# A change to a kernel

A Trainium2 kernel in Tile for eight cores. Each change is traced through the code before it is run; then its result is given, and at the end why.

## The inputs

From the reference program:

~~~python
D_MODEL = 1024
BATCH = 1
SEQ = 1024
DEPTH = 2
GRID_W = 64
CTX_LEN = 256
N_FOURIER_GROUPS = 4
FOURIER_GROUP_DIM = D_MODEL // 8
FOURIER_WIDTH = N_FOURIER_GROUPS * FOURIER_GROUP_DIM
N_SGU_HEADS = 4
SGU_HEAD_DIM = D_MODEL // 8
SGU_WIDTH = N_SGU_HEADS * SGU_HEAD_DIM
CHUNK = 128
EVEN_IN_WIDTH = FOURIER_WIDTH + 2 * SGU_WIDTH
EVEN_OUT_WIDTH = FOURIER_WIDTH + SGU_WIDTH
NA_HEADS = 16
NA_HEAD_DIM = D_MODEL // NA_HEADS
WIN_H = 8
WIN_W = 16
D_FF = 2816
CONV_W = 3
N_MOD = 6
EPS = 1e-6
NEG_INF = -1e30
N_EVEN = (DEPTH + 1) // 2
N_ODD = DEPTH // 2
kernel_name = "hybrid_fourier_sgu_natten_dit"
_drawn_inputs = setup_float32
def setup_float32(seed: int = 0) -> dict:
    key = jax.random.key(0)
    ks = jax.random.split(key, 24)
    nrm = jax.random.normal
    D = D_MODEL
    return {
        "x": nrm(ks[0], (BATCH, SEQ, D), jnp.float32),
        "c": nrm(ks[1], (BATCH, D), jnp.float32),
        "ctx": nrm(ks[2], (BATCH, CTX_LEN, D), jnp.float32),
        "c_ctx": nrm(ks[3], (D,), jnp.float32),
        "norm1_g": 1.0 + 0.1 * nrm(ks[4], (DEPTH, D), jnp.float32),
        "norm2_g": 1.0 + 0.1 * nrm(ks[5], (DEPTH, D), jnp.float32),
        "ada_w": 0.5 * D ** -0.5 * nrm(ks[6], (DEPTH, D, N_MOD * D), jnp.float32),
        "ada_b": 0.02 * nrm(ks[7], (DEPTH, N_MOD * D), jnp.float32),
        "even_w_in": D ** -0.5 * nrm(ks[8], (N_EVEN, D, EVEN_IN_WIDTH), jnp.float32),
        "even_w_s": CHUNK ** -0.5 * nrm(ks[9], (N_EVEN, N_SGU_HEADS, CHUNK, CHUNK), jnp.float32),
        "even_b_s": 1.0 + 0.1 * nrm(ks[10], (N_EVEN, N_SGU_HEADS, CHUNK), jnp.float32),
        "even_w_out": EVEN_OUT_WIDTH ** -0.5 * nrm(ks[11], (N_EVEN, EVEN_OUT_WIDTH, D), jnp.float32),
        "odd_w_qkv": D ** -0.5 * nrm(ks[12], (N_ODD, D, 3 * D), jnp.float32),
        "odd_q_g": 1.0 + 0.1 * nrm(ks[13], (N_ODD, NA_HEAD_DIM), jnp.float32),
        "odd_k_g": 1.0 + 0.1 * nrm(ks[14], (N_ODD, NA_HEAD_DIM), jnp.float32),
        "odd_rpb": 0.1 * nrm(ks[15], (N_ODD, NA_HEADS, 2 * WIN_H - 1, 2 * WIN_W - 1), jnp.float32),
        "odd_w_o": D ** -0.5 * nrm(ks[16], (N_ODD, D, D), jnp.float32),
        "ffn_w_up": D ** -0.5 * nrm(ks[17], (DEPTH, D, 2 * D_FF), jnp.float32),
        "ffn_conv_w": CONV_W ** -0.5 * nrm(ks[18], (DEPTH, CONV_W, D_FF), jnp.float32),
        "ffn_conv_b": 0.02 * nrm(ks[19], (DEPTH, D_FF), jnp.float32),
        "ffn_w_down": D_FF ** -0.5 * nrm(ks[20], (DEPTH, D_FF, D), jnp.float32),
    }
def setup_float32(seed=0):
    import zlib
    import numpy as np
    out = dict(_drawn_inputs(seed))
    spreads = {}
    factors = {'ctx': 2.769,
     'even_b_s': 3.456,
     'odd_q_g': 8.0,
     'odd_k_g': 8.0,
     'odd_rpb': 29.066,
     'ffn_conv_b': 8.0}
    for name, (base, spread) in spreads.items():
        noise = np.random.default_rng([zlib.crc32(name.encode()), seed]).standard_normal(out[name].shape)
        drawn = base * np.exp(spread * noise) if base else spread * noise
        out[name] = __import__('jax').numpy.asarray(drawn.astype(out[name].dtype))
    for name, factor in factors.items():
        out[name] = (out[name] * factor).astype(out[name].dtype)
    return out
def setup_inputs():
    return {k: jnp.asarray(v).astype(jnp.bfloat16) for k, v in setup_float32(0).items()}
~~~

## The kernel

This version passes the check below. Parts that the changes do not touch are left out, as marked.

~~~python
import math
from contextlib import ExitStack
import ml_dtypes
import numpy as np
import concourse.bass as bass
from concourse import mybir
from concourse.kernels.custom_comms.operand import DstId, remote_transfer
from concourse.libnrt import (
    PhysicalAddress,
    get_dma_mask_from_physical,
    logical_to_physical_core_id,
)
BF = mybir.dt.bfloat16
F32 = mybir.dt.float32
AF = mybir.ActivationFunctionType
ALU = mybir.AluOpType
AX = mybir.AxisListType
ALL = ("core_a", "core_b", "hbm")
PAIR = ("core_a", "core_b")
G8 = [list(range(8))]
EPS = 1e-6
NEG = -1e30
def input_shard_spec():
    return {
        "even_w_s": (None, PAIR, None, None),
        "even_b_s": (None, PAIR, None),
        "odd_rpb": (None, ALL, None, None),
        "ffn_conv_w": (None, None, "hbm"),
        "ffn_conv_b": (None, "hbm"),
        "ffn_w_down": (None, "hbm", None),
    }
OFFB = [0, 8, 24, 32]
ROW0 = [0, 4]
def host_tables():
# ... lines 35 to 72 left out
    for R in range(2):
# ... lines 74 to 84 left out
    return t
def phys_of(arm, r):
    return logical_to_physical_core_id(arm.logical - arm.logical % 8 + r, arm.node_id_4 & 1, trn_type="TRN2")
def kernel(tc, ins, outs):
    nc = tc.nc
    T = {k: nc.inline_tensor(v, name="tbl_" + k) for k, v in host_tables().items()}
    with (
        tc.sbuf_pool(name="sb", bufs=1) as sb,
        tc.sbuf_pool(name="wk", bufs=2) as wk,
        tc.psum_pool(name="ps", bufs=1) as pp,
        tc.tile_pool(name="dr", bufs=1, space=bass.MemoryType.DRAM) as dr,
    ):
        with tc.manual_schedule(engines={mybir.EngineType.Activation}):
            body(tc, nc, ins, outs, T, sb, wk, pp, dr)
def body(tc, nc, ins, outs, T, sb, wk, pp, dr):
    def big(name):
        return pp.tile([128, 1024], F32, name=name, tag="big", bufs=3)
    def sm(name, dt=F32):
        return pp.tile([128, 512 if dt == F32 else 1024], dt, name=name, tag="sm", bufs=2)
    cur = [None]
    def tl(shape, dt, name, **kw):
        return cur[0].tile(shape, dt, name=name, **kw)
    def tp(shape, dt, name, **kw):
        return sb.tile(shape, dt, name=name, **kw)
    def after(inst, gate, sync=True):
        if gate is not None:
            c = mybir.DependencyClass.Sync if sync else mybir.DependencyClass.NoSync
            tc.add_manual_dep(inst.ins, gate.ins.name, mybir.DependencyInfo(c, mybir.DependencyReason.DATA), reason="order of loads")
        return inst
    mm = nc.tensor.matmul
    pid = nc.sync.partition_id()
# ... lines 116 to 121 left out
    rs0 = tp([128, 8, 162], BF, "rs0")
    xT = tp([128, 8, 164], F32, "xT", tag="xT")
    e0 = [None, tp([128, 8, 12], F32, "e0_1")]
# ... lines 125 to 132 left out
    shared = [e0s, e0r, rFl, rFc, rGl, rGc, hpar0, rv0]
# ... lines 134 to 138 left out
    ident = tp([128, 128], BF, "ident")
    nc.scalar.dma_start(out=vC[0:8, :], in_=ins["c"][0].rearrange("(k p) -> k p", p=128))
    nc.scalar.dma_start(out=vC[8:16, :], in_=ins["c_ctx"][:].rearrange("(k p) -> k p", p=128))
    nc.scalar.dma_start(out=ident[:], in_=T["ident"][:, :])
    def load_ada(i, gate=None):
        src = ins["ada_w"][i].rearrange("(k p) n -> p k n", p=128)
        ts = tp([128, 8, 256], BF, f"adas{i}", tag="adas")
        tr = tp([128, 8, 512], BF, f"adar{i}", tag="adar")
        def do_s(gate=None):
            after(nc.sync.dma_start(out=ts[:], in_=src[:, :, bass.ds(pid * 256, 256)]), gate)
        def do_r(gate=None):
            for h in range(2):
                after(nc.sync.dma_start(out=tr[:, 4 * h:4 * h + 4, :], in_=src[:, 4 * h:4 * h + 4, bass.ds(pid * 512 + 2048, 512)]), gate)
        return (ts, tr), do_s, do_r
# ... lines 153 to 180 left out
    nc.sync.dma_start(out=masks[:], in_=T["masks"][bass.ds(pid, 1), :, :].rearrange("a p n -> (a p) n"))
    def load_sq(name, src, ks, t=None, gate=None):
        if t is None:
            t = tp([128, 8, 1024], BF, name, tag="wsq")
        s = src.rearrange("(k p) n -> p k n", p=128)
        for k in ks:
            after(nc.sync.dma_start(out=t[:, k:k + 2, :], in_=s[:, k:k + 2, :]), gate)
        return t
# ... lines 189 to 192 left out
    for r0, src in ((0, ins["ctx"][0][bass.ds((pid * 32 + 255) % 256, 1), :]), (1, ins["ctx"][0][bass.ds(pid * 32, 32), :]), (33, ins["ctx"][0][bass.ds((pid * 32 + 32) % 256, 1), :]),
                    (34, ins["x"][0][bass.ds((pid * 128 + 1023) % 1024, 1), :]), (35, ins["x"][0][bass.ds((pid * 128 + 128) % 1024, 1), :])):
# ... lines 195 to 207 left out
    scr1 = dr.tile([30, 128], BF, name="scr1")
    nc.sync.dma_start(out=scr1[:], in_=zp[:])
    scr2 = dr.tile([128, 736], BF, name="scr2")
# ... lines 211 to 219 left out
    def wup_tile(i, j0):
        pool, tag, bufs = (sb, "wupa", 2) if j0 < 4 else (wupb[0], "wupb", 4)
        return pool.tile([128, 8, 2, 256], BF, name=f"wup{i}_{j0}", tag=tag, bufs=bufs)
    def load_up(i, j0, gate=None):
        s = ins["ffn_w_up"][i].rearrange("(k p) n -> p k n", p=128)
        n = min(2, 11 - j0) * 128
        t = wup_tile(i, j0)
        for gv in range(2):
            after(nc.sync.dma_start(out=t[:, :, gv, 0:n], in_=s[:, :, bass.ds(par * 1408 + gv * 2816 + j0 * 128, n)]), gate)
        return t
    def load_dn(i, gate=None):
        dn = tp([128, 11, 1024], BF, f"wdn{i}", tag="wdn")
        s = ins["ffn_w_down"][i].rearrange("(j p) n -> p j n", p=128)
        for j0, j1 in ((0, 3), (3, 6), (6, 9), (9, 11)):
            after(nc.sync.dma_start(out=dn[:, j0:j1, :], in_=s[:, j0:j1, :]), gate)
        return dn
    ones = tp([128, 128], BF, "ones")
# ... lines 237 to 242 left out
    front.enter_context(tc.manual_schedule(engines={mybir.EngineType.PE, mybir.EngineType.DVE}))
# ... lines 244 to 252 left out
    cctx = ExitStack()
    cc = cctx.enter_context(tc.collective(replica_groups=G8, shared_outs=[b[:] for b in shared], sems=9))
    sems = list(cc.sems)
    def pair_send(sem, dst, src):
        for arm in tc.SwitchCoreId([mybir.EngineType.Pool], n=128):
            me = arm.logical % 8
            ps, pd = phys_of(arm, me), phys_of(arm, me ^ 1)
            pa = PhysicalAddress.from_phys(pd)
            cc.remote_dma_fused([
                remote_transfer(
                    dst_ids=[DstId(rid=pa.rid, pnc=pa.pnc)],
                    dma_engine_mask=get_dma_mask_from_physical(ps, pd),
                    remote_sem=sem.sem, src=src, dst=dst,
                )
            ])
    def exch(dst, src):
        sem = sems.pop()
        pair_send(sem, dst, src)
        cc.wait_inc(sem, 16, acquire=[dst])
    def bcast(dst, src):
        sem = sems.pop()
        inc = cc.remote_dma_broadcast_einops(dst, src, remote_sem=sem, repeat="R p f -> S p R f")
        return cc.wait_inc(sem, inc, acquire=[dst])
    def a2a(dst, src):
        sem = sems.pop()
        inc = cc.remote_dma_broadcast_einops(dst, src, remote_sem=sem, rearrange="R p S f -> S p R f")
        return cc.wait_inc(sem, inc, acquire=[dst])
    mods = [tp([128, 2, 48], F32, f"mod{i}") for i in range(2)]
    As = [[tp([128, 2, 8], F32, f"A{i}_{n}") for n in range(2)] for i in range(2)]
    def warm(p, t, n):
        for _ in range(n):
            mm(p[:, 0:512], lhsT=ones[:], rhs=t[:, 0, 0:512] if t.shape[2] >= 512 else t[:, 0:2, :].rearrange("p a b -> p (a b)"), start=True, stop=True)
    def ada_mm(i, part, mloc, o):
        nm, base = (2, 0) if part == 0 else (4, 2)
        p = sm(f"pada{i}{part}")
        for m in range(nm):
            for k in range(8):
                mm(p[:, 2 * m:2 * m + 2], lhsT=adaw[i][part][:, k, m * 128:(m + 1) * 128], rhs=svec[:, k, :], start=(k == 0), stop=(k == 7))
        nc.scalar.copy(mloc[:, o:o + nm, :], p[:, 0:2 * nm].rearrange("p (m v) -> p m v", v=2))
    def ada_put(i, part, e):
        nm, base = (2, 0) if part == 0 else (4, 16)
        b = vec0[:, 32 + 48 * i + base:32 + 48 * i + base + 8 * nm].rearrange("p (r m) -> p r m", r=8)
        for v in range(2):
            o = mods[i][:, v, base:base + 8 * nm].rearrange("p (r m) -> p r m", r=8)
            nc.vector.tensor_tensor(o, e.rearrange("p r (m v) -> p r m v", v=2)[:, :, :, v], b, op=ALU.add)
    def ada_A(i, n):
        a = As[i][n]
        sc = mods[i][:, :, 8 + 24 * n:16 + 24 * n]
        g = vec0[:, 16 * n + 8 * i:8 + 16 * n + 8 * i]
        nc.vector.tensor_scalar(a[:], sc, 1.0, None, op0=ALU.add)
        return nc.vector.tensor_tensor(a[:], a[:], g.unsqueeze(1).to_broadcast([128, 2, 8]), op=ALU.mult)
    def sh(i, n, v):
        return mods[i][:, v, 24 * n:24 * n + 8]
    def gate(i, n, v):
        return mods[i][:, v, 16 + 24 * n:24 + 24 * n]
    mls = tl([128, 2, 2], F32, "mls")
# ... lines 309 to 312 left out
    junk = [wk.tile([128, 1024], BF, name="junk", tag="qrr") for _ in range(2)]
    def rows_pow(a, b):
        nc.gpsimd.tensor_scalar(rst[:, a:b], ss[:, a:b], EPS, None, op0=ALU.add)
        nc.gpsimd.tensor_tensor(rst[:, a:b], rst[:, a:b], mhalf[:, a:b], op=ALU.pow)
    def rows_norm(i):
        nc.vector.tensor_scalar(xhf[:, i, :], xhf[:, i, :], rst[:, i:i + 1], None, op0=ALU.mult)
    def row_sq(i):
        if i % 2:
            nc.vector.scalar_tensor_tensor(junk[1][:], xhf[:, i, :], 1.0 / 1024, xhf[:, i, :], op0=ALU.mult, op1=ALU.mult, accum_out=ss[:, i:i + 1])
        else:
            nc.scalar.activation(junk[0][:], xhf[:, i, :], AF.Square, scale=1.0 / 32, accum_out=ss[:, i:i + 1])
    for i in range(5):
        row_sq(i)
    with tc.manual_schedule(engines={mybir.EngineType.Pool}):
# ... lines 327 to 343 left out
    def x_trans(k):
        p = ptx[k] = sm("ptx", BF)
        for i in range(5):
            nc.tensor.transpose(p[:, i * 128:(i + 1) * 128], xhf[:, i, k * 128:(k + 1) * 128], ident[:])
    def x_evac(k):
        p = ptx[k]
        for a, b, v in ((0, 512, 0), (512, 640, 1)):
            if k % 2:
                nc.scalar.activation(hT[:, k, a:b], p[:, a:b], AF.Identity, scale=A0[0][:, v, k:k + 1], bias=sh(0, 0, v)[:, k:k + 1])
            else:
                nc.vector.tensor_scalar(hT[:, k, a:b], p[:, a:b], A0[0][:, v, k:k + 1], sh(0, 0, v)[:, k:k + 1], op0=ALU.mult, op1=ALU.add)
    def in_fm(p, i, k):
        for a, b in ((0, 512), (512, 640)):
            mm(p[:, a:b], lhsT=win[:, k, i, :], rhs=hT[:, k, a:b], start=(k == 0), stop=(k == 7))
    def in_rows(k):
        for i in range(5):
            mm(pv[:, i * 128:(i + 1) * 128], lhsT=hT[:, k, i * 128:(i + 1) * 128], rhs=win[:, k, 2, :], start=(k == 0 and i % 4 == 0), stop=(k == 7), skip_group_check=True)
    x_trans(0)
    x_trans(1)
# ... lines 363 to 368 left out
    nc.vector.tensor_copy(fT[:, 0:512], pf[:, 0:512])
    nc.scalar.copy(fT[:, 512:640], pf[:, 512:640])
    fcs = tl([128, 5, 256], BF, "fcs")
    def ch_dft(i0, eng):
        p = sm("pdc")
        n = min(2, 5 - i0)
        for i in range(i0, i0 + n):
            mm(p[:, (i - i0) * 256:(i - i0 + 1) * 256], lhsT=fT[:, i * 128:(i + 1) * 128], rhs=cs128[:], start=True, stop=True)
        eng(fcs[:, i0:i0 + n, :], p[:, 0:n * 256].rearrange("p (a b) -> p a b", b=256))
    wsT = tl([128, 128], BF, "wsT")
    p = sm("pws", BF)
    nc.tensor.transpose(p[:, 0:128], ws[:], ident[:])
    nc.scalar.copy(wsT[:], p[:, 0:128])
    for k in range(3):
        in_rows(k)
    ch_dft(0, nc.vector.tensor_copy)
    ch_dft(2, nc.scalar.copy)
    for k in range(3, 6):
        in_rows(k)
# ... lines 388 to 396 left out
    vr = tl([128, 5], F32, "vr")
    nc.vector.tensor_scalar(vss[:], vss[:], 1.0 / 128, EPS, op0=ALU.mult, op1=ALU.add)
    nc.gpsimd.tensor_tensor(vr[:], vss[:], mhalf[:], op=ALU.pow)
    pF = big("pF")
    for q in range(2):
        for i in range(4):
            mm(pF[:, q * 512:q * 512 + 512], lhsT=fcs[:, i, q * 128:(q + 1) * 128], rhs=dftl[:, i, q, :], start=(i == 0), stop=(i == 3))
    pFc = sm("pFc")
    for q in range(2):
        mm(pFc[:, 0:256], lhsT=fcs[:, 4, q * 128:(q + 1) * 128], rhs=dftc[:, q, :], start=(q == 0), stop=(q == 1))
# ... lines 407 to 414 left out
    S_ = tl([128, 512], F32, "S_")
    nc.scalar.copy(S_[:], pF[:, 512:1024])
    nc.vector.tensor_tensor(Fl[:, 0:4, 1:129], pF[:, 0:512].rearrange("p (s w) -> p s w", w=128), S_[:].rearrange("p (s w) -> p s w", w=128), op=ALU.add)
    def rev(t, start, dims):
        a = t[:, 0:512]
        return bass.AP(a.tensor, a.offset + start, [list(a.ap[0])] + dims)
    nc.vector.tensor_tensor(Fl[:, 4, 2:129], rev(pF, 511, [[-1, 127]]), rev(S_, 511, [[-1, 127]]), op=ALU.subtract)
    nc.vector.tensor_tensor(Fl[:, 5:8, 1:129], rev(pF, 384, [[-128, 3], [-1, 128]]), rev(S_, 384, [[-128, 3], [-1, 128]]), op=ALU.subtract)
    nc.scalar.copy(Fl[:, 4, 1:2], pFc[:, 256:257])
    nc.scalar.copy(Fc[:, :, 1:33], pFc[:, 0:256].rearrange("p (s w) -> p s w", w=32))
    for t, w in ((Fl, 128), (Fc, 32)):
        nc.gpsimd.tensor_copy(t[:, 1:8, 0:1], t[:, 0:7, w:w + 1])
# ... lines 427 to 434 left out
    nc.vector.tensor_tensor(vc[:], vg[:], vr[:].unsqueeze(2).to_broadcast([128, 5, 128]), op=ALU.mult)
    pS = big("pS")
    for i in range(5):
        mm(pS[:, i * 128:(i + 1) * 128], lhsT=vc[:, i, :], rhs=wsT[:], start=True, stop=True)
    sg = tl([128, 5, 128], F32, "sg")
    nc.vector.tensor_tensor(sg[:], pS[:, 0:640].rearrange("p (a b) -> p a b", b=128), bsb[:].unsqueeze(1).to_broadcast([128, 5, 128]), op=ALU.add)
    mlr = tl([128, 4, 2], F32, "mlr")
    ada_mm(0, 1, mlr, 0)
    bcast(e0r[:], mlr[:].rearrange("p m v -> p (m v)"))
    p = sm("pxo", BF)
    for k in range(8):
        nc.tensor.transpose(p[:, k * 128:(k + 1) * 128], xo[:, k * 128:(k + 1) * 128], ident[:])
    nc.scalar.copy(xT[:, :, 1:129], p[:].rearrange("p (k n) -> p k n", n=128))
    p = sm("pxc", BF)
    for k in range(8):
        nc.tensor.transpose(p[:, k * 36:(k + 1) * 36], xc[:, k * 128:(k + 1) * 128], ident[0:36, 0:36])
    pk_ = p[:, 0:288].rearrange("p (k n) -> p k n", n=36)
    nc.scalar.copy(xT[:, :, 130:164], pk_[:, :, 0:34])
    nc.scalar.copy(xT[:, :, 0:1], pk_[:, :, 34:35])
    nc.scalar.copy(xT[:, :, 129:130], pk_[:, :, 35:36])
    p = sm("pv1", BF)
    nc.tensor.transpose(p[:, 0:24], v1[:, :], ident[0:24, 0:24])
    nc.tensor.transpose(p[:, 32:98], v2[:, :], ident[0:66, 0:66])
    nc.scalar.copy(vec1[:], p[:, 0:24])
    nc.scalar.copy(vec2[:], p[:, 32:98])
    for t, w, i0, base in ((Gl, 128, 0, 0), (Gc, 32, 4, 512)):
        n = 4 * w
# ... lines 462 to 470 left out
    def fold(o, rl, rc):
        vl = rl[:].rearrange("p (g e) f -> p g e f", e=2)
        vcx = rc[:].rearrange("p (g e) f -> p g e f", e=2)
        nc.vector.tensor_tensor(aT[:, o:o + 4, 0:130], vl[:, :, 0, :], vl[:, :, 1, :], op=ALU.add)
        return nc.vector.tensor_tensor(aT[:, o:o + 4, 130:164], vcx[:, :, 0, :], vcx[:, :, 1, :], op=ALU.add)
    aT_done = fold(0, rFl, rFc)
    ada_put(0, 1, e0r[:])
    ada_A(0, 1)
    def fm_stats(sq, W, nm, outs_, col=False):
        p = sm("pst" + nm)
        for k in range(8):
            mm(p[:, 0:W], lhsT=ones[:], rhs=sq[:, k, :], start=(k == 0), stop=(k == 7))
        if col:
            for k in range(8):
                mm(p[:, W:W + 1], lhsT=sq[:, k, 0:128], rhs=ones[:, 0:1], start=(k == 0), stop=(k == 7))
            W += 1
        lv = wk.tile([128, 164], F32, name="lv", tag="lv", bufs=1)
        nc.scalar.activation(lv[:, 0:W], p[:, 0:W], AF.Ln, bias=epst[:], scale=1.0 / 1024)
        for dst, a, b in outs_:
            done = nc.scalar.activation(dst, lv[:, a:b], AF.Exp, scale=-0.5)
        return done
    def halo_fix(dst, nsh, k0, k1, cols):
        for c, mc, v in cols:
            nc.vector.scalar_tensor_tensor(dst[:, k0:k1, c], dst[:, k0:k1, c], masks[:, mc:mc + 1], nsh[:, v, mc - 2, k0:k1], op0=ALU.mult, op1=ALU.add)
    def make_nsh(i, nm):
        nsh = tp([128, 2, 2, 8], F32, nm)
        for v in range(2):
            for e in range(2):
                nc.gpsimd.tensor_scalar(nsh[:, v, e, :], sh(i, 1, v), masks[:, 20 + e:21 + e], -1.0, op0=ALU.mult, op1=ALU.mult)
        return nsh
    def proj_res(i, w, a, W, segs, x, h, hp, rv, nsh, cols, nm, nwarm, between=None):
        nv = len(segs)
        sq = tl([128, 8, W], BF, "sq" + nm, tag="sq")
        for v in range(nv):
            nc.gpsimd.tensor_copy(h[:, :, W + v], sh(i, 1, v))
        P = [sm("py" + nm), sm("py" + nm), big("py" + nm), big("py" + nm)]
        def half(m0, ks):
            p = P[m0 // 2]
            for m in (m0, m0 + 1):
                c = (m - m0) * W
                for k in ks:
                    mm(p[:, c:c + W], lhsT=w[:, k, m * 128:(m + 1) * 128], rhs=a[:, k, :], start=(k == 0 and m == m0), stop=(k == 7), skip_group_check=True)
        wt = big("warm" + nm)
        warm(wt, w, nwarm)
        for m0 in range(0, 8, 2):
            half(m0, range(4))
        if between:
            between()
        for m0 in range(0, 8, 2):
            half(m0, range(4, 8))
        for m0 in range(0, 8, 2):
            p = P[m0 // 2]
            for m in (m0, m0 + 1):
                c = (m - m0) * W
                for s0, s1, v, _ in segs:
                    nc.vector.scalar_tensor_tensor(x[:, m, s0:s1], p[:, c + s0:c + s1], gate(i, 0, v)[:, m:m + 1], x[:, m, s0:s1], op0=ALU.mult, op1=ALU.add)
                    nc.scalar.activation(h[:, m, s0:s1], x[:, m, s0:s1], AF.Identity, scale=As[i][1][:, v, m:m + 1])
                nc.gpsimd.tensor_tensor(sq[:, m, :], x[:, m, :], x[:, m, :], op=ALU.mult)
            if m0 in (2, 6):
                halo_fix(h, nsh, m0 - 2, m0 + 2, cols)
                f = lambda t: t[:, m0 - 2:m0 + 2, :].rearrange("p a b -> p (a b)")
                exch(f(hp), f(h))
        fm_stats(sq, W, nm, [(rv[:, 0, :], 0, W)])
        for c, mc, v in cols:
            nc.vector.tensor_scalar(rv[:, 0, c:c + 1], rv[:, 0, c:c + 1], masks[:, mc:mc + 1], masks[:, mc + 18:mc + 19], op0=ALU.mult, op1=ALU.add)
        exch(rv[:, 1, :], rv[:, 0, :])
    seg0 = [(0, 130, 0, 0), (130, 164, 1, 130)]
    x1 = xT
    wup0 = [load_up(0, j0, aT_done) for j0 in (0, 2)]
    adaw[1], ada1_s, ada1_r = load_ada(1)
    proj_res(0, wout, aT, 164, seg0, x1, hown0, hpar0, rv0, make_nsh(0, "nsh0"), [(0, 2, 0), (129, 3, 0), (130, 2, 1), (163, 3, 1)], "a", 4, between=lambda: fold(4, rGl, rGc))
    front.close()
    nc.scalar.preload_act_table_set("silu_and_others")
    cctx.close()
    s1a.close()
    wupb = [None]
    s1b = ExitStack()
    wb = ExitStack()
    wupb[0] = wb.enter_context(tc.sbuf_pool(name="wupb", bufs=1, reuse_waits="tile"))
    s2a = wb.enter_context(tc.sbuf_pool(name="s2a", bufs=1, reuse_waits="tile"))
    hall = [s2a.tile([128, 8, 2, 160], BF, name=f"hall{i}", tag=f"hall{i}") for i in range(4)]
    rvall = s2a.tile([128, 8, 161], F32, name="rvall")
    xbr = s2a.tile([128, 8, 16], F32, name="xbr")
    rO = s2a.tile([128, 8, 130], BF, name="rO")
    hpar1 = s2a.tile([128, 8, 131], BF, name="hpar1")
    rv1 = s2a.tile([128, 2, 130], F32, name="rv1")
    rs1 = s2a.tile([128, 1024], BF, name="rs1")
    PC = [(0, 512), (512, 768), (768, 1024)]
    obuf = [dr.tile([8, 128, b - a], BF, name=f"obuf{a}") for a, b in PC]
    shared = [e0[1], rs0] + hall + [rvall, xbr, rO, hpar1, rv1, rs1] + obuf
    cur[0] = s1b.enter_context(tc.sbuf_pool(name="s1b", bufs=1, reuse_waits="tile"))
    def ffn_up(i, W, segs, hown, hpar, rv, wup, act, hook, hook_own=None):
        nv = len(segs)
        WW = W + nv
        P = {}
        w3 = tp([128, 11], F32, f"w3_{i}")
        nc.vector.tensor_tensor(w3[:], vec2[:, 33 * i:33 * i + 11], vec2[:, 33 * i + 11:33 * i + 22], op=ALU.add)
        nc.vector.tensor_tensor(w3[:], w3[:], vec2[:, 33 * i + 22:33 * i + 33], op=ALU.add)
        def part(j, b):
            h = (hown, hpar)[b]
            p = P[j]
            for gv in range(2):
                o = gv * 512 + b * WW
                for k in range(8):
                    last = mm(p[:, o:o + WW], lhsT=wup[j // 2][:, k, gv, (j % 2) * 128:(j % 2) * 128 + 128], rhs=h[:, k, :], start=(k == 0), stop=(k == 7))
            return last
        pend = []
        def evac(j):
            p = P[j]
            gp = p[:, 0:2 * WW].rearrange("p (b w) -> p b w", b=2)
            vp = p[:, 512:512 + 2 * WW].rearrange("p (b w) -> p b w", b=2)
            w_ = [vec2[:, 33 * i + 11 * t + j:33 * i + 11 * t + j + 1] for t in range(3)]
            cb = vec1[:, 11 * i + j:1 + 11 * i + j]
            bb = wk.tile([128, 4], F32, name="bb", bufs=3)
            nc.vector.tensor_scalar(bb[:, 0:nv], p[:, W:WW], w3[:, j:j + 1], cb, op0=ALU.mult, op1=ALU.add)
            nc.vector.tensor_copy(bb[:, 2:2 + nv], p[:, 512 + W:512 + WW])
            T_ = wk.tile([128, 2, W], F32, name="Tt", tag="wA", bufs=3)
            nc.vector.tensor_tensor(T_[:], gp[:, :, 0:W], rv[:], op=ALU.mult)
            t = wk.tile([128, 2, W - 2], F32, name="ct", tag="qrr")
            nc.scalar.mul(t[:], T_[:, :, 0:W - 2], w_[0])
            U = wk.tile([128, 2, W - 2], BF, name="Ut", tag="wC")
            nc.vector.tensor_tensor(U[:], vp[:, :, 1:W - 1], rv[:, :, 1:W - 1], op=ALU.mult)
            nc.vector.scalar_tensor_tensor(t[:], T_[:, :, 1:W - 1], w_[1], t[:], op0=ALU.mult, op1=ALU.add)
            nc.vector.scalar_tensor_tensor(t[:], T_[:, :, 2:W], w_[2], t[:], op0=ALU.mult, op1=ALU.add)
            if pend:
                fin(*pend.pop())
            pend.append((j, t, U, bb))
        def fin(j, t, U, bb):
            s = wk.tile([128, 2, W - 2], BF, name="st", tag="wD")
            for a, b, v in segs:
                nc.scalar.activation(s[:, :, a:b], t[:, :, a:b], AF.Silu, bias=bb[:, v:v + 1])
                nc.scalar.activation(U[:, :, a:b], U[:, :, a:b], AF.Identity, bias=bb[:, 2 + v:3 + v])
            nc.gpsimd.tensor_tensor(act[:, j], U[:], s[:], op=ALU.mult)
        def second(j):
            last = part(j, 1)
            hook(j, last)
            evac(j)
        for j in range(11):
            P[j] = big(f"pup{i}")
            last = part(j, 0)
            if hook_own:
                hook_own(j, last)
            if j == 2:
                second(0)
            if j >= 2:
                second(j - 1)
        second(10)
        fin(*pend.pop())
    act0 = tl([128, 11, 2, 162], BF, "act0")
    st0 = {}
    bias = tp([128, 2, 8, 384], BF, "bias")
    selm = tp([128, 4096], BF, "selm", tag="wsq")
    sel = selm[:, 0:1024].rearrange("p (b e n) -> p b e n", b=4, e=2)
    nmask = selm[:, 1024:4096].rearrange("p (t n) -> p t n", t=8)
    def build_bias(gate_):
        for h in range(2):
            for R in range(2):
                for B in range(4):
                    base = s2.offset + (h * 4 + B) * 16 * 736 + (11 - 4 * R) * 32
                    src = bass.AP(s2.tensor, base, [[736, 16], [-32, 8], [1, 384]])
                    after(nc.sync.dma_start(out=bias[:, h, R * 4 + B, :], in_=src), gate_)
    def load_masks(gate_):
        after(nc.sync.dma_start(out=sel, in_=T["sel"][:, :].rearrange("p (b e n) -> p b e n", b=4, e=2)), gate_)
        after(nc.sync.dma_start(out=nmask, in_=T["nmask"][:, :, :]), gate_)
    wqkv = tp([128, 8, 3, 128], BF, "wqkv")
    blk = tp([128, 128], BF, "blk")
    def hook_own(j, last):
        if j == 1:
# ... lines 639 to 641 left out
            ada1_r(last)
            st0["wdn"] = load_dn(0, last)
            s = ins["odd_w_qkv"][0].rearrange("(k p) n -> p k n", p=128)
            for i in range(3):
                after(nc.sync.dma_start(out=wqkv[:, :, i, :], in_=s[:, :, bass.ds(pid * 128 + i * 1024, 128)]), last)
            after(nc.sync.dma_start(out=blk[:], in_=T["blk"][:, :]), last)
            load_masks(last)
            build_bias(last)
    def hook0(j, last):
        if j == 8:
            ada_mm(1, 0, ml1, 0)
            ada_mm(1, 1, ml1, 2)
            bcast(e0[1][:], ml1[:].rearrange("p m v -> p (m v)"))
        if j == 10:
            ada_put(1, 0, e0[1][:, :, 0:4])
            ada_put(1, 1, e0[1][:, :, 4:12])
            ada_A(1, 0)
            ada_A(1, 1)
    ml1 = tl([128, 6, 2], F32, "ml1")
    cc = cctx.enter_context(tc.collective(replica_groups=G8, shared_outs=[b[:] for b in shared], sems=22))
    sems[:] = list(cc.sems)
    ffn_up(0, 164, [(0, 130, 0), (130, 162, 1)], hown0, hpar0, rv0, wup0, act0, hook0, hook_own)
    wdn0, wup1 = st0["wdn"], []
    shb = tl([128, 8, 128], BF, "shb")
    shd = tl([128, 8], F32, "shd")
# ... lines 667 to 679 left out
    def dn_send(m0):
        f = lambda t: t[:, m0:m0 + 2, :].rearrange("p a b -> p (a b)")
        exch(f(rs0), f(ps0))
    def dn_recv(m0):
        for m in (m0, m0 + 1):
            for s0, s1, v, _ in seg1:
                nc.vector.scalar_tensor_tensor(x2[:, m, s0:s1], rs0[:, m, s0:s1], gate(0, 1, v)[:, m:m + 1], x1[:, m, s0 + 1:s1 + 1], op0=ALU.mult, op1=ALU.add)
            for a, b, v, oa in ((0, 128, 0, 0), (130, 162, 1, 128)):
                nc.scalar.activation(hq[m // 2][:, m % 2, oa:oa + b - a], x2[:, m, a:b], AF.Identity, scale=A1[0][:, v, m:m + 1])
            nc.gpsimd.tensor_tensor(sq[:, m, :], x2[:, m, :], x2[:, m, :], op=ALU.mult)
        i = m0 // 2
        bcast(hall[i][:].rearrange("p r a b -> p r (a b)"), hq[i].rearrange("p a b -> p (a b)"))
    for m0 in range(0, 8, 2):
        pp_, po_ = big("pdn0p"), sm("pdn0o")
        for b, p in ((1, pp_), (0, po_)):
            for m in (m0, m0 + 1):
# ... lines 696 to 698 left out
            if b:
                nc.scalar.copy(ps0[:, m0:m0 + 2, :], p[:, 0:324].rearrange("p (m w) -> p m w", m=2))
        for m in (m0, m0 + 1):
            c = (m - m0) * 162
            for s0, s1, v, _ in seg1:
                nc.vector.scalar_tensor_tensor(x1[:, m, s0 + 1:s1 + 1], po_[:, c + s0:c + s1], gate(0, 1, v)[:, m:m + 1], x1[:, m, s0 + 1:s1 + 1], op0=ALU.mult, op1=ALU.add)
        dn_send(m0)
        if m0:
            dn_recv(m0 - 2)
    dn_recv(6)
    pb = sm("pb")
    for i in range(2):
        for k in range(8):
# ... lines 712 to 721 left out
    ordered = ExitStack()
    ordered.enter_context(tc.manual_schedule(engines={mybir.EngineType.PE, mybir.EngineType.DVE}))
    pk, pkc, pq = big("pk"), sm("pkc"), big("pq")
    def qk_mm(k):
        hh = hall[k // 2][:, :, k % 2, :]
        st, sp = (k == 0), (k == 7)
        for a in range(2):
            mm(pk[:, a * 512:(a + 1) * 512], lhsT=wqkv[:, k, 1, :], rhs=hh[:, 4 * a:4 * a + 4, 0:128], start=st, stop=sp)
        mm(pkc[:, 0:256], lhsT=wqkv[:, k, 1, :], rhs=hh[:, :, 128:160], start=st, stop=sp)
        for a in range(2):
            mm(pq[:, a * 512:(a + 1) * 512], lhsT=wqkv[:, k, 0, :], rhs=hh[:, 4 * a:4 * a + 4, 0:128], start=st, stop=sp)
    for k in range(4):
        qk_mm(k)
    st_done = fm_stats(sq, 162, "b", [(rvq[:, 0:128], 0, 128), (rvq[:, 128:161], 130, 163)], col=True)
    rv_sent = bcast(rvall[:], rvq[:])
    xb = tp([128, 8, 2], F32, "xb")
    nc.vector.tensor_copy(xb[:, :, 0:1], x2[:, :, 0:1])
    nc.vector.tensor_copy(xb[:, :, 1:2], x2[:, :, 127:128])
    bcast(xbr[:], xb[:].rearrange("p k e -> p (k e)"))
    for k in range(4, 8):
        qk_mm(k)
    s1b.close()
    s2_ = ExitStack()
    cur[0] = s2_.enter_context(tc.sbuf_pool(name="s2", bufs=1, reuse_waits="tile"))
    qk = tl([128, 2304], BF, "qk", tag="qk")
    qh = qk[:, 0:1024].rearrange("p (a b c r) -> p a b c r", a=2, b=4, c=16)
    kh = qk[:, 1024:2304]
    hctx = tl([128, 4, 2, 256], BF, "hctx", tag="hctx")
    for i in range(4):
        nc.gpsimd.tensor_copy(hctx[:, i].rearrange("p a (r c) -> p a r c", r=8), hall[i][:, :, :, 128:160].rearrange("p r a c -> p a r c"))
    vctx = tl([128, 2, 128], BF, "vctx")
    pvv = big("pvv")
    def v_mm(*Rs):
        for R in Rs:
            for k in range(8):
                mm(pvv[:, R * 128:(R + 1) * 128], lhsT=hall[k // 2][:, R, k % 2, 0:128], rhs=wqkv[:, k, 2, :], start=(k == 0), stop=(k == 7))
    Vw = [None] * 4
    def v_win(B):
        Vw[B] = tl([128, 4, 128], BF, f"Vw{B}", tag=f"Vw{B}")
        p = sm("pvw")
        for e in range(2):
            mm(p[:, 0:512], lhsT=sel[:, B, e, :], rhs=vsb[:].rearrange("p (i e) d -> p e i d", e=2)[:, e], start=(e == 0), stop=(e == 1))
        nc.scalar.copy(Vw[B][:].rearrange("p i d -> p (i d)"), p[:, 0:512])
    gq, gk = vec1[:, 22:23], vec1[:, 23:24]
    gqk = tl([128, 1], F32, "gqk")
    nc.vector.scalar_tensor_tensor(gqk[:], gq, 0.125, gk, op0=ALU.mult, op1=ALU.mult)
    def add_mask(h, R):
        nc.vector.tensor_tensor(bias[:, h, 4 * R:4 * R + 4, :], bias[:, h, 4 * R:4 * R + 4, :], nmask[:, 4 * R:4 * R + 4, :], op=ALU.add)
    for R in range(2):
# ... lines 771 to 775 left out
    Q = {}
    def sA(i):
        ps, a, n, b_, o, rvv = segs[i]
        kr = wk.tile([128, 512], F32, name="kr", tag="wA", bufs=3)
        r_ = rvv.shape[1]
        Q["inst"] = nc.vector.tensor_tensor(kr[:, 0:n].rearrange("p (r c) -> p r c", r=r_), ps[:, a:a + n].rearrange("p (r c) -> p r c", r=r_), rvv, op=ALU.mult)
        sq_ = wk.tile([128, 512], BF, name="qsq", tag="wC")
        Q[i] = [kr, sq_, None]
    def sQ(i):
        kr, sq_, _ = Q[i]
        n, b_ = segs[i][2], segs[i][3]
        nc.scalar.activation(sq_[:, 0:n], kr[:, 0:n], AF.Square, bias=b_)
    def sQp(i):
        kr, sq_, _ = Q[i]
        nc.gpsimd.tensor_scalar(kr[:], kr[:], segs[i][3], None, op0=ALU.add)
        nc.gpsimd.tensor_tensor(sq_[:], kr[:], kr[:], op=ALU.mult)
    def sG(i, added):
        kr = Q[i][0]
        if added:
            nc.gpsimd.tensor_scalar(kr[:], kr[:], gqk[:], None, op0=ALU.mult)
        else:
            nc.gpsimd.tensor_scalar(kr[:], kr[:], segs[i][3], gqk[:], op0=ALU.add, op1=ALU.mult)
    def sB(i):
        n = segs[i][2]
        p = sm("pqs")
        mm(p[:, 0:n], lhsT=blk[:], rhs=Q[i][1][:, 0:n], start=True, stop=True)
        rr = wk.tile([128, 512], F32, name="qrr")
        nc.scalar.activation(rr[:, 0:n], p[:, 0:n], AF.Ln, bias=epst[:], scale=1.0 / 64)
        nc.scalar.activation(rr[:, 0:n], rr[:, 0:n], AF.Exp, scale=-0.5)
        Q[i][2] = rr
    def sC(i, added=False):
        ps, a, n, b_, o, _ = segs[i]
        kr, _, rr = Q[i]
        if o is not None and added:
            nc.vector.tensor_tensor(kh[:, o:o + n], kr[:, 0:n], rr[:, 0:n], op=ALU.mult)
        elif o is not None:
            nc.vector.scalar_tensor_tensor(kh[:, o:o + n], kr[:, 0:n], b_, rr[:, 0:n], op0=ALU.add, op1=ALU.mult)
        else:
            R = a // 512
            eng = nc.gpsimd if R else nc.vector
            v4 = lambda x: x.rearrange("p (r b c) -> p r b c", b=4, c=16)
            for B in range(4):
# ... lines 818 to 820 left out
    rvc = tl([1, 256], F32, "rvc", tag="Vw0")
    nc.gpsimd.tensor_copy(rvc[:].rearrange("p (r c) -> p r c", r=8), rvall[0:1, :, 128:160])
    rcol = tl([128, 2], F32, "rcol")
    pool_order = ExitStack()
    pool_order.enter_context(tc.manual_schedule(engines={mybir.EngineType.Pool}))
    vsb = tl([128, 8, 128], BF, "vsb", tag="oT")
    def v_row(R0, R1):
        nc.vector.tensor_tensor(vsb[:, R0:R1, :], pvv[:, R0 * 128:R1 * 128].rearrange("p (r d) -> p r d", d=128), rvall[:, R0:R1, 160:161].to_broadcast([128, R1 - R0, 128]), op=ALU.mult)
    v_mm(0, 1)
    sA(0)
# ... lines 831 to 833 left out
    kr_done = Q["inst"]
    wo = load_sq("wo", ins["odd_w_o"][0], (0, 2, 4, 6), gate=None)
    for j0 in (0, 2, 4, 6, 8):
        wup1.append(load_up(1, j0, kr_done))
# ... lines 838 to 844 left out
    v_mm(4)
    prc = sm("prc")
    for a in range(2):
        mm(prc[:, a:1 + a], lhsT=rvc[0:1, a * 128:(a + 1) * 128], rhs=onef[:], start=True, stop=True)
    nc.vector.tensor_copy(rcol[:], prc[:, 0:2])
    sA(3)
    sB(2)
    sQ(3)
    sG(3, False)
    v_mm(5, 6, 7)
    sC(1)
    v_row(0, 4)
    sB(3)
    pvc = sm("pvc")
    for a in range(2):
        for k in range(8):
# ... lines 861 to 864 left out
    sQp(4)
    sG(4, True)
    for e in range(2):
        nc.vector.scalar_tensor_tensor(vctx[:, e, :], pvc[:, e * 128:(e + 1) * 128], rcol[:, e:e + 1], bvt[:], op0=ALU.mult, op1=ALU.add)
    for B in range(3):
        v_win(B)
# ... lines 871 to 873 left out
    NU = len(units)
    SP, PE_, PT, DEN, NM, OS = {}, {}, {}, {}, {}, {}
    first = []
    sbuf2 = [big("psc0"), big("psc1")]
    def a_scores(u):
        if u >= NU:
            return
        R, B, h = units[u]
        h0, h1 = 64 * h, 64 * h + 64
        q_ = qh[h0:h1, R, B].rearrange("p c r -> p (c r)")
        p = SP[u] = sbuf2[u % 2]
        mm(p[:, 128:512], lhsT=ident[:], rhs=bias[:, h, R * 4 + B, :], start=True, stop=False)
        mm(p[:, 128:512], lhsT=q_, rhs=k4[h0:h1, ROW0[R]:ROW0[R] + 12, OFFB[B]:OFFB[B] + 32], start=False, stop=True)
        mm(p[:, 512:768], lhsT=q_, rhs=kh[h0:h1, 1024:1280], start=True, stop=True)
    def a_max(u):
        if u >= NU:
            return
        NM[u] = wk.tile([128, 1], F32, name="nm", bufs=3)
        nc.vector.tensor_reduce(NM[u][:], SP[u][:, 128:768], axis=AX.X, op=ALU.max, negate=True)
    def a_exp(u):
        if u >= NU:
            return
        if u % 2 == 0:
            DEN[u // 2] = wk.tile([128, 2], F32, name="den", bufs=3)
        PE_[u] = wk.tile([128, 640], BF, name="pe_", tag="wD")
        nc.scalar.activation(PE_[u][:], SP[u][:, 128:768], AF.Exp, bias=NM[u][:], accum_out=DEN[u // 2][:, u % 2:u % 2 + 1])
    def a_trans(u):
        if u >= NU:
            return
        pt = sm("pt", BF)
        for t in range(5):
            nc.tensor.transpose(pt[:, t * 128:(t + 1) * 128], PE_[u][:, t * 128:(t + 1) * 128], ident[:])
        PT[u] = wk.tile([128, 5, 128], BF, name="pT", bufs=3)
        PT[u, 1] = pt
    def a_copy(u):
        if u < NU:
            eng = nc.scalar.copy if u % 2 else nc.vector.tensor_copy
            eng(PT[u][:].rearrange("p a b -> p (a b)"), PT[u, 1][:, 0:640])
    def a_pv(j):
        R, B, _ = units[2 * j]
        for h in range(2):
            h0, h1 = 64 * h, 64 * h + 64
            for t in range(5):
                rhs = Vw[B][:, R + t, h0:h1] if t < 3 else vctx[:, t - 3, h0:h1]
                i_ = mm(pvo[:, h0:h1], lhsT=PT[2 * j + h][:, t, :], rhs=rhs, start=(t == 0), stop=(t == 4))
        first.append(i_)
    def a_osb(j):
        nc.vector.reciprocal(DEN[j][:], DEN[j][:])
        OS[j] = wk.tile([128, 128], BF, name="osb")
        nc.vector.tensor_tensor(OS[j][:].rearrange("p (h d) -> p h d", h=2), pvo[:, 0:128].rearrange("p (h d) -> p h d", h=2), DEN[j][:].unsqueeze(2).to_broadcast([128, 2, 64]), op=ALU.mult)
    def a_po(j):
        nc.tensor.transpose(pob[:, 0:128], OS[j][:], ident[:])
        return pob
    def a_oT(j, po):
        R, B, _ = units[2 * j]
        nc.vector.tensor_scalar(
            oT[:, 4 * R:4 * R + 4, 1:129].rearrange("p s (e b c) -> p s e b c", e=2, b=4)[:, :, :, B, :],
            po[:, 0:128].rearrange("p (c s e) -> p s e c", s=4, e=2), bqk[:, 4:5], None, op0=ALU.add,
        )
    a_scores(0)
# ... lines 934 to 938 left out
    sB(4)
    sC(4)
    pvo = big("pvo")
    pob = pvo[:, 512:576].bitcast(BF)
    oT = tl([128, 8, 130], BF, "oT", tag="oT")
    nc.gpsimd.memset(oT[:, 0, 0:1], 0.0)
    nc.gpsimd.memset(oT[:, 7, 129:130], 0.0)
    def residual_halo():
        x3 = tp([128, 8, 130], F32, "x3", tag="adas")
        nc.gpsimd.tensor_copy(x3[:, :, 1:129], x2[:, :, 0:128])
        xv = xbr[:].rearrange("p r (k e) -> p k r e", e=2)
        for e, col, m0 in ((1, 0, 4), (0, 129, 12)):
            t = wk.tile([128, 8, 8], F32, name="hx")
            nc.gpsimd.tensor_tensor(t[:], xv[:, :, :, e], masks[:, m0:m0 + 8].unsqueeze(1).to_broadcast([128, 8, 8]), op=ALU.mult)
            nc.vector.tensor_reduce(x3[:, :, col], t[:], axis=AX.X, op=ALU.add)
        return x3
    for i in range(NU + 1):
        if i == 9:
            x3 = residual_halo()
            pool_order.close()
        a_scores(i + 2)
        if i < NU:
            a_exp(i + 1)
            a_trans(i)
        a_max(i + 2)
        a_copy(i)
        if i % 2 == 1 and i > 2:
            j = (i - 3) // 2
            po = a_po(j)
            a_oT(j, po)
        if i % 2 == 0 and i >= 2:
            a_pv(i // 2 - 1)
            a_osb(i // 2 - 1)
    po = a_po(NU // 2 - 1)
    a_oT(NU // 2 - 1, po)
    ordered.close()
    S = {"first": first[0]}
    nc.vector.tensor_copy(oT[:, 1:8, 0:1], oT[:, 0:7, 128:129])
    nc.vector.tensor_copy(oT[:, 0:7, 129:130], oT[:, 1:8, 1:2])
    a2a(rO[:], oT[:])
    seg3 = [(0, 130, 0, 0)]
    hown1 = tp([128, 8, 131], BF, "hown1", tag="hown")
    proj_res(1, wo, rO, 130, seg3, x3, hown1, hpar1, rv1, make_nsh(1, "nsh1"), [(0, 2, 0), (129, 3, 0)], "c", 8)
    nc.scalar.preload_act_table_set("silu_and_others")
    act1 = tp([128, 11, 2, 128], BF, "act1", tag="xT")
    def hook1(j, last):
        if j == 0:
            wup1.append(load_up(1, 10, last))
            st0["wdn1"] = load_dn(1, last)
    ffn_up(1, 130, [(0, 128, 0)], hown1, hpar1, rv1, wup1, act1, hook1)
    gx = tp([128, 2, 1024], F32, "gx", tag="adar")
    g2b, xr = gx[:, 0], gx[:, 1]
    for k0 in (0, 4):
        p = sm("pg2")
        for k in range(k0, k0 + 4):
            dg = wk.tile([128, 128], BF, name="dg")
            nc.vector.tensor_scalar(dg[:], ident[:], gate(1, 1, 0)[:, k:k + 1], None, op0=ALU.mult)
            mm(p[:, (k - k0) * 128:(k - k0 + 1) * 128], lhsT=ones[:], rhs=dg[:], start=True, stop=True)
        nc.scalar.copy(g2b[:, k0 * 128:(k0 + 4) * 128], p[:, 0:512])
    xhi = s2a.tile([128, 8, 128], BF, name="xhi", tag="hall0")
    xlo = s2a.tile([128, 8, 128], BF, name="xlo", tag="hall1")
    nc.gpsimd.tensor_copy(xhi[:], x3[:, :, 1:129])
    nc.gpsimd.tensor_tensor(xlo[:], x3[:, :, 1:129], xhi[:], op=ALU.subtract)
    for k0 in (0, 4):
        p = sm("pxr")
        for k in range(k0, k0 + 4):
            c = (k - k0) * 128
            mm(p[:, c:c + 128], lhsT=xhi[:, k, :], rhs=ident[:], start=True, stop=False)
            mm(p[:, c:c + 128], lhsT=xlo[:, k, :], rhs=ident[:], start=False, stop=True)
        nc.scalar.copy(xr[:, k0 * 128:(k0 + 4) * 128], p[:, 0:512])
    ps1 = s2a.tile([128, 1024], BF, name="ps1", tag="hall2")
    z1 = tl([128, 1024], F32, "z1", tag="qk")
    orow = s2a.tile([128, 1024], BF, name="orow", tag="hall3")
    for i, (a, b) in enumerate(PC):
        p = big("pdn1")
        n = b - a
        for e in (1, 0):
            for j in range(11):
                mm(p[:, e * 512:e * 512 + n], lhsT=act1[:, j, e, :], rhs=st0["wdn1"][:, j, a:b], start=(j == 0), stop=(j == 10))
            if e == 1:
                nc.vector.tensor_tensor(ps1[:, a:b], p[:, 512:512 + n], g2b[:, a:b], op=ALU.mult)
                exch(rs1[:, a:b], ps1[:, a:b])
            else:
                nc.vector.tensor_tensor(z1[:, a:b], p[:, 0:n], g2b[:, a:b], op=ALU.mult)
                nc.vector.tensor_tensor(z1[:, a:b], z1[:, a:b], xr[:, a:b], op=ALU.add)
        nc.vector.tensor_tensor(orow[:, a:b], z1[:, a:b], rs1[:, a:b], op=ALU.add)
        sem = sems.pop()
        inc = cc.remote_dma_broadcast_einops(obuf[i][:].rearrange("r p f -> (r p) f"), orow[:, a:b], remote_sem=sem, repeat="R p f -> S (R p) f")
        cc.wait_inc(sem, inc, acquire=[obuf[i][:]])
        nc.sync.dma_start(out=outs[0][0].rearrange("(r p) n -> r p n", p=128)[:, :, a:b], in_=obuf[i][:])
    cctx.close()
    s2_.close()
    wb.close()
~~~

## The check

Each version is built for the chip and then run in the instruction-level simulator with its race detector on. The run must end, and the outputs must be finite and agree with the reference within bounds. A version can fail by a data race, a semaphore race, a deadlock, NaN or inf, wrong values, a read of memory that it has not written, or a refusal by the build. The simulator fills memory that was never written with NaN and refuses most reads of bytes that still belong to an earlier tile. Tile gives a tile its slot at its first write; tiles of one tag take their slots in the order in which the code first writes them, while other ready work may be reordered; a deadlock over slots is found when the kernel is built. The race detector takes semaphore waits and drains, with what follows from them, as order. Queue order serves between TensorE's matmuls and transposes, except in the row-tile case below; on another engine it does not order a compute instruction's write after an earlier compute instruction's read, whatever the distance. It also counts as data races, when nothing orders them, two engines on one PSUM bank and 32-partition quadrant, reads included; two matmuls from different row tiles of one tiling mode into one bank and quadrant; and two Pool instructions in which different Q7 cores both read or both write the same 16 partitions, the cores being counted from each operand's start partition. A wait on an engine's compute instruction covers its earlier compute instructions. Most reads of SBUF or PSUM bytes last written under another tensor's name are refused, padding included.

## Change 1, to the kernel above

~~~diff
--- before.py
+++ after.py
@@ -555,9 +555,7 @@
     hpar1 = s2a.tile([128, 8, 131], BF, name="hpar1")
     rv1 = s2a.tile([128, 2, 130], F32, name="rv1")
     rs1 = s2a.tile([128, 1024], BF, name="rs1")
-    PC = [(0, 512), (512, 768), (768, 1024)]
-    obuf = [dr.tile([8, 128, b - a], BF, name=f"obuf{a}") for a, b in PC]
-    shared = [e0[1], rs0] + hall + [rvall, xbr, rO, hpar1, rv1, rs1] + obuf
+    shared = [e0[1], rs0] + hall + [rvall, xbr, rO, hpar1, rv1]
     cur[0] = s1b.enter_context(tc.sbuf_pool(name="s1b", bufs=1, reuse_waits="tile"))
     def ffn_up(i, W, segs, hown, hpar, rv, wup, act, hook, hook_own=None):
         nv = len(segs)
@@ -981,51 +979,88 @@
     proj_res(1, wo, rO, 130, seg3, x3, hown1, hpar1, rv1, make_nsh(1, "nsh1"), [(0, 2, 0), (129, 3, 0)], "c", 8)
     nc.scalar.preload_act_table_set("silu_and_others")
     act1 = tp([128, 11, 2, 128], BF, "act1", tag="xT")
+    tail = {}
     def hook1(j, last):
+        nonlocal cc
+        if j == 5:
+            tail["g"] = [tp([128, 8, 512], BF, f"gat{i}", tag="wupa", bufs=2) for i in range(2)]
+            cctx.close()
+            cc = cctx.enter_context(tc.collective(replica_groups=G8, shared_outs=[rs1[:]] + [g[:] for g in tail["g"]], sems=6))
+            sems[:] = list(cc.sems)
         if j == 0:
             wup1.append(load_up(1, 10, last))
             st0["wdn1"] = load_dn(1, last)
     ffn_up(1, 130, [(0, 128, 0)], hown1, hpar1, rv1, wup1, act1, hook1)
     gx = tp([128, 2, 1024], F32, "gx", tag="adar")
     g2b, xr = gx[:, 0], gx[:, 1]
-    for k0 in (0, 4):
-        p = sm("pg2")
-        for k in range(k0, k0 + 4):
-            dg = wk.tile([128, 128], BF, name="dg")
-            nc.vector.tensor_scalar(dg[:], ident[:], gate(1, 1, 0)[:, k:k + 1], None, op0=ALU.mult)
-            mm(p[:, (k - k0) * 128:(k - k0 + 1) * 128], lhsT=ones[:], rhs=dg[:], start=True, stop=True)
-        nc.scalar.copy(g2b[:, k0 * 128:(k0 + 4) * 128], p[:, 0:512])
+    dgs = s2a.tile([128, 8, 128], BF, name="dgs", tag="hall3")
+    for k in range(8):
+        nc.gpsimd.tensor_scalar(dgs[:, k, :], ident[:], gate(1, 1, 0)[:, k:k + 1], None, op0=ALU.mult)
+    def tail_gate():
+        for k0 in (0, 4):
+            p = sm("pg2")
+            for k in range(k0, k0 + 4):
+                mm(p[:, (k - k0) * 128:(k - k0 + 1) * 128], lhsT=ones[:], rhs=dgs[:, k, :], start=True, stop=True)
+            nc.scalar.copy(g2b[:, k0 * 128:(k0 + 4) * 128], p[:, 0:512])
     xhi = s2a.tile([128, 8, 128], BF, name="xhi", tag="hall0")
     xlo = s2a.tile([128, 8, 128], BF, name="xlo", tag="hall1")
     nc.gpsimd.tensor_copy(xhi[:], x3[:, :, 1:129])
     nc.gpsimd.tensor_tensor(xlo[:], x3[:, :, 1:129], xhi[:], op=ALU.subtract)
-    for k0 in (0, 4):
-        p = sm("pxr")
-        for k in range(k0, k0 + 4):
-            c = (k - k0) * 128
-            mm(p[:, c:c + 128], lhsT=xhi[:, k, :], rhs=ident[:], start=True, stop=False)
-            mm(p[:, c:c + 128], lhsT=xlo[:, k, :], rhs=ident[:], start=False, stop=True)
-        nc.scalar.copy(xr[:, k0 * 128:(k0 + 4) * 128], p[:, 0:512])
+    def tail_x():
+        for k0 in (0, 4):
+            p = sm("pxr")
+            for k in range(k0, k0 + 4):
+                c = (k - k0) * 128
+                mm(p[:, c:c + 128], lhsT=xhi[:, k, :], rhs=ident[:], start=True, stop=False)
+                mm(p[:, c:c + 128], lhsT=xlo[:, k, :], rhs=ident[:], start=False, stop=True)
+            nc.scalar.copy(xr[:, k0 * 128:(k0 + 4) * 128], p[:, 0:512])
     ps1 = s2a.tile([128, 1024], BF, name="ps1", tag="hall2")
     z1 = tl([128, 1024], F32, "z1", tag="qk")
-    orow = s2a.tile([128, 1024], BF, name="orow", tag="hall3")
-    for i, (a, b) in enumerate(PC):
-        p = big("pdn1")
-        n = b - a
-        for e in (1, 0):
-            for j in range(11):
-                mm(p[:, e * 512:e * 512 + n], lhsT=act1[:, j, e, :], rhs=st0["wdn1"][:, j, a:b], start=(j == 0), stop=(j == 10))
-            if e == 1:
-                nc.vector.tensor_tensor(ps1[:, a:b], p[:, 512:512 + n], g2b[:, a:b], op=ALU.mult)
-                exch(rs1[:, a:b], ps1[:, a:b])
-            else:
-                nc.vector.tensor_tensor(z1[:, a:b], p[:, 0:n], g2b[:, a:b], op=ALU.mult)
-                nc.vector.tensor_tensor(z1[:, a:b], z1[:, a:b], xr[:, a:b], op=ALU.add)
-        nc.vector.tensor_tensor(orow[:, a:b], z1[:, a:b], rs1[:, a:b], op=ALU.add)
-        sem = sems.pop()
-        inc = cc.remote_dma_broadcast_einops(obuf[i][:].rearrange("r p f -> (r p) f"), orow[:, a:b], remote_sem=sem, repeat="R p f -> S (R p) f")
-        cc.wait_inc(sem, inc, acquire=[obuf[i][:]])
-        nc.sync.dma_start(out=outs[0][0].rearrange("(r p) n -> r p n", p=128)[:, :, a:b], in_=obuf[i][:])
+    wdn1 = st0["wdn1"]
+    def to_root(sem, g, a, b):
+        n = 0
+        arms = list(range(128))
+        for arm in tc.SwitchCoreId([mybir.EngineType.Pool], n=128):
+            me = arm.logical % 8
+            root = phys_of(arm, 0)
+            if me == 0:
+                n = sum(bin(get_dma_mask_from_physical(phys_of(arm, r), root)).count("1") for r in range(1, 8))
+                cc.wait_inc(sem, n, acquire=[g[:, :, a:b]])
+                continue
+            ps = phys_of(arm, me)
+            pa = PhysicalAddress.from_phys(root)
+            cc.remote_dma_fused([
+                remote_transfer(
+                    dst_ids=[DstId(rid=pa.rid, pnc=pa.pnc)],
+                    dma_engine_mask=get_dma_mask_from_physical(ps, root),
+                    remote_sem=sem.sem, src=g[:, 0, a:b], dst=g[:, me, a:b],
+                )
+            ])
+    def down(p, e, a, b, js):
+        for j in js:
+            mm(p, lhsT=act1[:, j, e, :], rhs=wdn1[:, j, a:b], start=(j == 0), stop=(j == 10))
+    with tc.manual_schedule(engines={mybir.EngineType.PE, mybir.EngineType.DVE}):
+        tail_gate()
+        tail_x()
+        p1 = big("pdn1")
+        down(p1[:, 0:512], 1, 0, 512, range(9))
+        down(p1[:, 512:1024], 1, 512, 1024, range(9))
+        down(p1[:, 0:512], 1, 0, 512, (9, 10))
+        down(p1[:, 512:1024], 1, 512, 1024, (9, 10))
+        for i in range(2):
+            a, b = i * 512, i * 512 + 512
+            nc.vector.tensor_tensor(ps1[:, a:b], p1[:, a:b], g2b[:, a:b], op=ALU.mult)
+            exch(rs1[:, a:b], ps1[:, a:b])
+        for a, b in ((0, 512), (512, 768), (768, 1024)):
+            p = (big if a else sm)("pdn1")
+            down(p[:, 0:b - a], 0, a, b, range(11))
+            nc.vector.tensor_tensor(xr[:, a:b], xr[:, a:b], rs1[:, a:b], op=ALU.add)
+            nc.vector.tensor_tensor(z1[:, a:b], p[:, 0:b - a], g2b[:, a:b], op=ALU.mult)
+            g, o = tail["g"][a // 512], a // 512 * 512
+            nc.vector.tensor_tensor(g[:, 0, a - o:b - o], z1[:, a:b], xr[:, a:b], op=ALU.add)
+            to_root(sems.pop(), g, a - o, b - o)
+            with tc.If(pid == 0):
+                nc.sync.dma_start(out=outs[0][0].rearrange("(r p) n -> p r n", p=128)[:, :, a:b], in_=g[:, :, a - o:b - o])
     cctx.close()
     s2_.close()
     wb.close()
~~~

### Trace

1. Hunks, in order.
 (a) `PC`, `obuf` and their DRAM tiles go; `shared` for the second collective loses `rs1` and `obuf`. `sems=22` stays.
 (b) `hook1` at `j == 5` makes two `gat` tiles under tag `wupa`, closes `cctx`, opens a third collective with 6 semaphores and refills `sems`.
 (c) `dg` becomes `dgs` in tag `hall3`, written by Pool; the gate and residual matmuls move into `tail_gate` and `tail_x`.
 (d) `orow` goes; `to_root` is new, with a send on seven cores and a wait on one.
 (e) The down projection becomes one two-bank tile `p1` for the partner half, then three tiles for the own half, under manual order for PE and DVE.
 (f) The output DMA moves under `tc.If(pid == 0)`, from SBUF tile `g`.

2. Semaphores. Uses printed in the second collective: 1 for `e0[1]`, 4 `dn_send`, 4 `hall`, 1 `rvall`, 1 `xbr`, 1 `rO`, 3 in `proj_res`: 15. The old tail took 3 exchanges and 3 broadcasts, making 21 of 22, so a spare was already tolerated. The new tail takes 2 exchanges and 3 `to_root` calls, 5 of 6. `sems[:] = list(cc.sems)` drops the unused old ones. No pop from an empty list.

3. Do the `gat` tiles get their slots? `wupa` has 2 buffers. A `wup` tile is 8*2*256*2 = 8192 bytes a partition; `gat` is 8*512*2 = 8192. First writes under the tag run wup0_0, wup0_2, wup1_0, wup1_2, gat0, gat1. `wup[j // 2]` for those two serves j = 0 to 3. `second(5)` is called in loop trip 6, after `part(6, 0)`; `second(3)` ran in trip 4. All readers of both tiles are therefore traced before the tiles are made, and none of them needs `gat`. No slot cycle. Load 10 uses `wupb`, whose four tiles are 4, 6, 8 and 10.

4. Does closing the collective inside `ffn_up` cut off a transfer? The last transfers of the second are `exch(f(hp), f(h))` and `exch(rv[:, 1, :], rv[:, 0, :])` in `proj_res`, each with its `cc.wait_inc` traced before `ffn_up`. The next transfer is the `rs1` exchange, after the reopening. `nonlocal cc` rebinds the name that `pair_send` and `exch` read, so they use the new object. The first collective is closed and reopened through the same `cctx`. `rs1` is in the third list and is written nowhere before.

5. Tags `hall0` to `hall3` are reused by `xhi`, `xlo`, `ps1` and `dgs`. `dgs` is 2048 bytes in a 5120-byte slot. All 8 slices are written by Pool from SBUF `ident` and `gate(1, 1, 0)`, before `tail_gate` reads them. Pool touches no PSUM here. The collective that shared `hall3` is closed by then.

6. PSUM. `tail_gate` takes two `sm` tiles, `tail_x` two more, each freed by a ScalarE copy; with 2 buffers the third waits for the first copy, whose matmuls are earlier on PE. `p1` spans two banks, and each 512-column group starts with `start=(j == 0)` in its own bank. The split range(9), then (9, 10), still adds each j once. DVE reads `p1[:, 0:512]` while PE may write only the other bank or another tile. The Trainium skill's page on PSUM makes the collision unit a bank and a quadrant, so those pass. The last three tiles are one `sm` and two `big`; with `p1` that is three of three `big`.

7. DVE order: `ps1` halves 0 and 1, then `xr += rs1`, `z1`, `g`. First piece: `rs1[:, 0:512]` arrives from exchange 0. Second and third: `rs1[:, 512:768]` and `[:, 768:1024]`, both from exchange 1. `xr` columns come from `tail_x`, `g2b` from `tail_gate`. The sum equals the old one: own half times gate, plus residual, plus the partner's gated half.

8. Indices of `g`. Piece 0: `tail["g"][0]`, columns 0:512. Piece 1: `tail["g"][1]`, 0:256. Piece 2: the same tile, 256:512. Core r writes its own `g[:, 0]` and sends it to core 0's `g[:, r]`; core 0's own rows stay at 0. The output view `"(r p) n -> p r n"` puts `g[p, r]` into row 128r + p, core r's rows. Every one of the eight rows has a writer on core 0, under the same tile name.

9. Count of the wait. `n` sums the set bits of each sender's mask for r = 1 to 7. `exch` waits for 16 with a mask from the same function. The Trainium skill's DMA page has each participating engine post one increment, which agrees with a sum of set bits. The full sum is waited for, so no partial arrival passes. Each piece has its own semaphore, so increments of different pieces cannot be confused.

10. Can the waits form a cycle? Core 0's Pool may wait for piece 0 from seven cores. Each of these needs only its exchange 0, and both halves' `ps1` writes and exchanges precede piece 0 in the code. Even if core 0 held exchange 1 back behind that wait, piece 0 elsewhere does not need exchange 1. No cycle.

11. Is the output DMA ordered after the arrivals? `cc.wait_inc(sem, n, acquire=[g[:, :, a:b]])` claims all rows of those columns, and the DMA reads exactly those. The wait sits inside one arm of a Pool switch; the builder's treatment of a wait in an arm is not shown. Piece 2 arrives in columns 256:512 while SP may read 0:256, which are disjoint bytes.

12. Who writes `outs` on cores 1 to 7? Nobody: the only writes sit under `tc.If(pid == 0)`, and the old code wrote the whole output on every core. If every core's copy is compared, unwritten NaN appears there. The check speaks of outputs agreeing with the reference and names no core, and `input_shard_spec` covers inputs only. The printed lines leave this open. On core 0 the output is complete: three column ranges, 0:512, 512:768 and 768:1024, by eight row blocks.

13. Weighing. Slots, banks, semaphore counts, order and indices all close on core 0. The riskiest new access is the SP read of `g` rows 1 to 7, closed by `cc.wait_inc(sem, n, acquire=[g[:, :, a:b]])`. The main remaining doubt is step 12, an unwritten output on seven cores, followed by the wait inside a switch arm. The forecast is a narrow pass, with NaN in the other cores' outputs as the leading alternative.

Verdict before the run: it passes the check (chance of passing: 54 in 100).

### Result

The version passed the check.

## Why change 1 passed

A near version read memory that it had not written, or went out of bounds:

~~~text
concourse.bass_interp.WorkerFailure: Worker process crashed during simulation: 3 (exit code 1), 7 (exit code 1), 8 (exit code 1)
Worker 3 raised RuntimeError: Attempt to read data for sbuf tensor gat0_4142 (id: 305) accessed memory that's potentially conflicting with
- wup1_0_2779 (line 222, id: 185)
(The other workers' errors are in this exception's `raised`, and on stderr.)
~~~

From that version to this one:

~~~diff
--- before.py
+++ after.py
@@ -1060,5 +1060,6 @@
             nc.vector.tensor_tensor(g[:, 0, a - o:b - o], z1[:, a:b], xr[:, a:b], op=ALU.add)
             to_root(sems.pop(), g, a - o, b - o)
-            nc.sync.dma_start(out=outs[0][0].rearrange("(r p) n -> p r n", p=128)[:, :, a:b], in_=g[:, :, a - o:b - o])
+            with tc.If(pid == 0):
+                nc.sync.dma_start(out=outs[0][0].rearrange("(r p) n -> p r n", p=128)[:, :, a:b], in_=g[:, :, a - o:b - o])
     cctx.close()
     s2_.close()
~~~

The riskiest access is the read in `in_=g[:, :, a - o:b - o]`. It takes all eight rows of a `gat` tile, but only core 0 ever receives rows 1 to 7. In `to_root` the arm `if me == 0` announces `n`; every other core sends its row with `src=g[:, 0, a:b]` and `dst=g[:, me, a:b]` to `phys_of(arm, 0)`. On cores 1 to 7 only `g[:, 0]` is written, by the DVE add.

`with tc.If(pid == 0)` confines the read to the core whose eight rows are all written: row 0 locally, rows 1 to 7 by the seven senders. The near version lacks only that line, and its message shows the consequence: a read of `gat0` met bytes of `wup1_0`. That fits tag `wupa` with `bufs=2`, where the tiles in order are wup0_0, wup0_2, wup1_0, wup1_2, gat0, gat1. The message does not say which rows were read, but row 0 is written on every core and the passing version only keeps this DMA off cores 1 to 7, so the refused bytes are in rows 1 to 7 there. The deciding rule is the check's: most reads of SBUF or PSUM bytes last written under another tensor's name are refused.

On core 0, `acquire=[g[:, :, a:b]]` makes the later output DMA wait for all of `n`, although the wait is announced inside a switch arm.

On a chip. No chip run of this version is shown, and a pass in the simulator leaves that open.

The trace in hindsight. The trace reached the pass, but only half closed the real risk. Step 8 established that on core 0 all eight rows are written. Step 13 credited the wait alone and left out `tc.If(pid == 0)`, which step 12 treated as a danger, although it prevents the near version's refused read on the other cores.

Step 10 is false in "Core 0's Pool may wait for piece 0 from seven cores": `cc.wait_inc` by default executes nothing and holds no engine; later accesses to `g` wait. Its finding of no cycle stands.

The pass settles step 12's doubt: leaving `outs` unwritten on seven cores does not fail this check. Step 11's doubt is closed by the rule that a dependent after the join waits for the largest count over the arms.

To carry over. When an all-core broadcast becomes a gather to one core, check on every other core that no remaining read covers the rows only the root receives, especially when the tile reuses another tile's slot.
